# A change to a kernel

A Trainium2 kernel in raw Bass. Each change is traced through the code before it is run; then its result is given, and at the end why.

## The inputs

From the reference program:

~~~python
D_MODEL = 1024
BATCH = 1
SEQ = 256
DEPTH = 2
N_A = DEPTH // 2
N_B = DEPTH - N_A
N_DENSE = (DEPTH + 1) // 2
N_MOE = DEPTH // 2
GLA_HEADS = 4
GLA_DK = D_MODEL // 2 // GLA_HEADS
GLA_DV = D_MODEL // GLA_HEADS
GLA_QK = GLA_HEADS * GLA_DK
GLA_V = GLA_HEADS * GLA_DV
GLA_GATE_RANK = 16
GLA_GATE_NORM = 16.0
GLA_CHUNK = 64
GLA_IN = 2 * GLA_QK + GLA_V + GLA_GATE_RANK + GLA_V
SB_HEADS = 8
SB_HEAD_DIM = D_MODEL // SB_HEADS
SB_BLOCK = 128
FFN_DIM = 2816
N_EXPERTS = 8
TOP_K = 2
EXPERT_DIM = 3584
RMS_EPS = 1e-6
HEAD_DIM = 64
A_HEADS = 16
A_WIDTH = A_HEADS * HEAD_DIM
DILATED_PAIRS = ((128, 1), (512, 4), (2048, 16))
B_HEADS = D_MODEL // (2 * HEAD_DIM)
B_QK_WIDTH = 2 * B_HEADS * HEAD_DIM
B_V_DIM = 2 * HEAD_DIM
B_WIDTH = B_HEADS * B_V_DIM
IN_WIDTHS = (A_WIDTH, A_WIDTH, A_WIDTH, A_WIDTH,
             B_QK_WIDTH, B_QK_WIDTH, B_WIDTH, B_WIDTH,
             D_MODEL, D_MODEL)
IN_TOTAL = sum(IN_WIDTHS)
ROPE_THETA = 500000.0
ROPE_DIM = HEAD_DIM // 4
def setup_inputs(seed=0):
    out = dict(first_inputs(seed))
    for name, value in second_inputs(seed + 1).items():
        if name != "x":
            out[name + "_2"] = value
    return out
def setup_inputs(seed=0):
    import zlib
    import numpy as np
    out = dict(_drawn_inputs(seed))
    spreads = {}
    factors = {'norm_w_2': 3.996, 'lambda_k1_2': 3.127, 'subln_w_2': 8.0}
    for name, (base, spread) in spreads.items():
        noise = np.random.default_rng([zlib.crc32(name.encode()), seed]).standard_normal(out[name].shape)
        drawn = base * np.exp(spread * noise) if base else spread * noise
        out[name] = jnp.asarray(drawn.astype(out[name].dtype))
    for name, factor in factors.items():
        out[name] = (out[name] * factor).astype(out[name].dtype)
    return out
~~~

## The kernel

This version passes the check below. Parts that the changes do not touch are left out, as marked.

~~~python
import math
from contextlib import ExitStack, nullcontext
import concourse.bass as bass
from concourse import mybir
F32 = mybir.dt.float32
F32R = mybir.dt.float32r
I32 = mybir.dt.int32
ALU = mybir.AluOpType
ACT = mybir.ActivationFunctionType
AX = mybir.AxisListType.X
P = 128
D = 1024
S = 256
TT = S // P
# ... lines 15 to 23 left out
N_EXPERTS, EXPERT_DIM = 8, 3584
N_PAIRS = N_EXPERTS // 2
FC = 256
FFN_STEPS = FFN_DIM // FC
MOE_STEPS = EXPERT_DIM // FC
CAP = P
A_H, A_HD = 16, 64
B_H, B_HD = 8, 64
NEG = -1e30
SLOT = 4 * 512
SPLIT = 3
# ... lines 35 to 80 left out
class Stream:
# ... lines 82 to 90 left out
        self.last = {}
# ... lines 92 to 110 left out
        self.last[name] = n
# ... lines 112 to 131 left out
    def round_tile(self, act, place, memory, landed, value, before, first_half=None):
# ... lines 133 to 138 left out
        self.nc.scalar.activation(self.high[:, place, FIRST], memory[:, FIRST], ACT.Copy).then_inc(self.rounded_first, 1)
        if first_half is not None:
            act.wait_ge(landed, value)
        self.nc.scalar.activation(self.high[:, place, SECOND], memory[:, SECOND], ACT.Copy).then_inc(self.rounded, 1)
# ... lines 143 to 161 left out
def matmul3(nc, out, x, w, start, stop, **more):
    nc.tensor.matmul(out, x[0], w[0], start=start, stop=False, **more)
    nc.tensor.matmul(out, x[0], w[1], start=False, stop=False, **more)
    return nc.tensor.matmul(out, x[1], w[0], start=False, stop=stop, **more)
class Core:
    pass
def build(nc, I, out, stop=None, cap=CAP):
    with ExitStack() as ctx:
        K = Core()
        K.nc, K.I, K.ctx, K.cap = nc, I, ctx, cap
        K.block = ctx.enter_context(nc.Block())
        def sb(name, shape, dt=F32):
            return room(ctx, nc, name, shape, dt)
        K.h = sb("h", [P, TT, D])
        K.xT = (sb("xT_high", [P, KC, S], F32R), sb("xT_low", [P, KC, S], F32R))
        K.xn = sb("xn", [P, TT, D])
        K.ring = sb("ring", [P, RING, SLOT])
        high, low = sb("w_high", [P, SPLIT, SLOT], F32R), sb("w_low", [P, SPLIT, SLOT], F32R)
        K.consts = sb("consts_sb", [P, N_CONST])
        K.gains = sb("gains_sb", [P, N_GAINS])
        K.stat, K.sums, K.sums2 = sb("stat", [P, 4, TT]), sb("sums", [P, 2, TT]), sb("sums_again", [P, 2, TT])
        K.rstd, K.rstd1 = sb("rstd", [P, TT]), sb("rstd_first", [P, TT])
        K.bank = [ctx.enter_context(nc.psum_tensor(f"bank{i}", [P, 512], F32)) for i in range(8)]
        K.W = Stream(nc, ctx, "w_", high, low)
        K.s_x00, K.s_x01, K.s_half, K.s_x1, K.s_ident, K.s_consts, K.s_out = (ctx.enter_context(nc.semaphore(n)) for n in ("x_loaded_00", "x_loaded_01", "first_half_landed", "x_loaded_1", "ident_loaded", "consts_loaded", "out_stored"))
        K.mm, K.evac_act, K.evac_dve = (Sem(nc, ctx, n) for n in ("matmul", "evac_act", "evac_dve"))
        K.norm = {n: Sem(nc, ctx, n) for n in ("sumsq", "var", "std", "rstd", "xT_psum", "xT_high", "xT_low", "rowed", "sumsq2", "chain_norm", "std2",
                                               "h_scaled", "scaled_first", "scaled")}
        K.norm["chain"] = K.norm["chain_norm"]
        K.wr = tuple(sb("route_w_" + n, [P, KC, N_EXPERTS], F32R) for n in ("high", "low"))
        K.s_wr_high, K.s_wr_low = (ctx.enter_context(nc.semaphore("route_w_" + n)) for n in ("rounded", "rest"))
        K.gains_twice = sb("gains_twice", [P, KC])
        K.s_twice = ctx.enter_context(nc.semaphore("gains_twice"))
        K.w_router = sb("w_router", [P, KC, N_EXPERTS])
        K.s_router = ctx.enter_context(nc.semaphore("moe_router_loaded"))
        K.s_rows = ctx.enter_context(nc.semaphore("rows_loaded"))
        K.s_rowed = ctx.enter_context(nc.semaphore("rows_times_norm"))
        K.row_of_norm, K.row_last = sb("row_of_norm", [P, D]), sb("row_last", [P, D])
        K.lam_in = sb("lam_in", [P, 2, 4, B_HD])
        K.sems = {}
        for n in (
            "roped", "roped_b", "qk_turned", "q_out", "k_out", "score", "masked", "exp", "weights", "turned", "pT", "values", "silu",
# ... lines 204 to 206 left out
        K.hy = K.sems
        K.const = lambda name: K.consts[:, C_AT[name][0]:C_AT[name][0] + C_AT[name][1]]
        K.ident = K.const("ident")
        K.slots = [(i, K.ring[:, i, :]) for i in range(RING)]
        before_hybrid = ctx.enter_context(ExitStack())
        wide = room(before_hybrid, nc, "ring_wide", [P, RING_WIDE - RING, SLOT], F32)
        K.slots_wide = K.slots + [(RING + i, wide[:, i, :]) for i in range(RING_WIDE - RING)]
# ... lines 214 to 281 left out
def plan_proj(K, name, n, slots, head=False, given=0):
# ... lines 283 to 292 left out
    I, wide = K.I, K.slots_wide
    K.t_gla = plan_proj(K, "gla_in_tiles", 6, wide, True)
    K.t_gla_out = plan_proj(K, "gla_out_tiles", 2, wide, True)
    K.t_ffn = {u: K.W.plan(wide, tile_parts(I["ffn_tiles"][i])) for i, u in enumerate(step_order(FFN_STEPS))}
    K.t_sb = [K.W.plan(wide, tile_parts(I["sb_in_tiles"][2 * SB_BLOCKS[j][0] + half])) for j, half in tile_order(6, True)]
    K.t_sb_out = plan_proj(K, "sb_out_tiles", 2, wide, True)
# ... lines 299 to 304 left out
class Turn:
    def __init__(self, K, targets, banks, ready):
        self.K, self.targets, self.banks, self.ready, self.nt = K, targets, banks, ready, len(targets)
# ... lines 308 to 321 left out
        K = self.K
# ... lines 323 to 330 left out
    def act(self, act, n):
        K = self.K
        for j, (_, dst) in enumerate(self.targets):
            for t in range(TT):
# ... lines 335 to 338 left out
                for c in range(4):
                    last = K.nc.scalar.activation(self.piece(dst[0], n, t, c), K.bank[self.banks[n][t]][:, c * P:(c + 1) * P], ACT.Copy,
# ... lines 341 to 343 left out
        K = self.K
# ... lines 345 to 352 left out
    def squares(self, act, n, scratch=None):
        K = self.K
        for t in range(TT):
            act.wait_ge(*self.ready(n, t))
            cols = slice(512 * n, 512 * (n + 1))
            K.nc.scalar.activation(K.xn[:, t, cols] if scratch is None else scratch[t][:], K.h[:, t, cols], ACT.Square, accum_out=K.sums[:, n, t:t + 1]).then_inc(K.norm["sumsq"].sem, 1)
# ... lines 359 to 362 left out
    def late(self, dve):
# ... lines 364 to 366 left out
        self.K.nc.vector.scalar_tensor_tensor(out=self.K.stat[:, 0, :], in0=self.K.sums[:, 0, :], scalar=EPS * D, in1=self.K.sums[:, 1, :],
                                              op0=ALU.add, op1=ALU.add).then_inc(self.K.norm["var"].sem, 1)
# ... lines 369 to 374 left out
class LastNorm(Turn):
# ... lines 376 to 382 left out
        K = self.K
# ... lines 384 to 390 left out
    def scale_first(self, act):
        K = self.K
        for n in range(2):
            self.wait(act, "rowed", 2 * n + 1)
            cols = slice(512 * n, 512 * (n + 1))
            K.nc.scalar.activation(K.h[:, 0, cols], K.h[:, 0, cols], ACT.Copy, scale=K.rstd[:, 0:1]).then_inc(K.norm["scaled_first"].sem, 1)
    def scale_second(self, dve):
        K = self.K
        self.wait(dve, "rowed", 2)
        K.nc.vector.tensor_scalar(K.h[:, 1, 0:512], K.h[:, 1, 0:512], K.rstd[:, 1:2], None, ALU.mult).then_inc(K.norm["scaled"].sem, 1)
        K.nc.vector.scalar_tensor_tensor(out=K.h[:, 1, 512:D], in0=K.h[:, 1, 512:D], scalar=K.rstd[:, 1:2], in1=self.row[:, 512:D],
                                         op0=ALU.mult, op1=ALU.mult).then_inc(K.norm["scaled"].sem, 1)
class TurnTwice(Turn):
# ... lines 404 to 411 left out
        K = self.K
# ... lines 413 to 417 left out
    def squares_again(self, act, n):
        K = self.K
        for t in range(TT):
            self.wait(act, "rowed", 2 * n + t + 1)
            cols = slice(512 * n, 512 * (n + 1))
            K.nc.scalar.activation(K.xn[:, t, cols], K.h[:, t, cols], ACT.Square, accum_out=K.sums2[:, n, t:t + 1]).then_inc(K.norm["sumsq2"].sem, 1)
    def inverse(self, dve):
        K, n = self.K, 0
# ... lines 426 to 441 left out
        K = self.K
# ... lines 443 to 458 left out
    def late(self, dve):
        K = self.K
# ... lines 461 to 467 left out
def project(K, blocks, lhs, dst=None, head=None, tail=None, lhs_ready=(), target=lambda j: 0):
# ... lines 469 to 478 left out
    with nullcontext(K.block) as block:
# ... lines 480 to 504 left out
        def _(act):
# ... lines 506 to 508 left out
            for v, (j, half) in enumerate(order):
# ... lines 510 to 517 left out
                if half == 1 and not add:
                    act.wait_ge(K.mm.sem, K.mm.at(j + 1))
                    nc.scalar.activation(dst(j, 0), K.bank[(2 * j) % 4][:], ACT.Copy, scale=K.rstd[:, 0:1]).then_inc(K.evac_act.sem, 1)
                W.prepare(act, "act", first + v + 1 + SPLIT)
        @block.vector
        def _(dve):
# ... lines 524 to 526 left out
            for v, (j, half) in enumerate(order):
# ... lines 528 to 532 left out
                if head and v == 4:
                    head.late(dve)
# ... lines 535 to 557 left out
        last = matmul3(nc, bank[:], tuple(x[:, kk, t * P:(t + 1) * P] for x in lhs), W.operand(place, slice(k * 512, (k + 1) * 512)),
                       start=(kk == 0), stop=(kk == KC - 1))
    return last
def transposes(nc, K, bank, srcs, width=P):
    for j, src in enumerate(srcs):
        last = nc.tensor.transpose(bank[:, j * width:(j + 1) * width], src, K.ident)
    return last
def gla(K, head):
    nc, W, B = K.nc, K.W, K.bank
# ... lines 567 to 570 left out
    with ExitStack() as ctx:
        def sb(name, shape):
            return room(ctx, nc, name, shape, F32)
# ... lines 574 to 601 left out
        pair = lambda b: b[:].rearrange("p (h s) -> p h s", h=2)
        quad = lambda b: b[:].rearrange("p (h s) -> p h s", h=4)
        heads = lambda g: (2 * g, 2 * g + 1)
        ev = Sems(K, ("w_lr_high", "w_lr_low", "diag", "rows_psum", "rows", "lr", "lrT", "sigmoid", "z", "ln", "b", "exp", "end", "endexp", "qk_turned", "qd", "turned", "pT", "score", "masked", "values_out", "state", "silu",
# ... lines 606 to 620 left out
        with nullcontext(K.block) as block:
# ... lines 622 to 629 left out
            def _(pe):
# ... lines 631 to 655 left out
                def gate():
# ... lines 657 to 718 left out
                gate()
# ... lines 720 to 764 left out
            def _(act):
# ... lines 766 to 773 left out
                def block_out(j):
                    act.wait_ge(K.mm.sem, K.mm.at(j + 1))
                    nc.scalar.activation(U[:, 0, 512 * j:512 * (j + 1)], B[(2 * j) % 4][:], ACT.Copy, scale=K.rstd[:, 0:1]).then_inc(K.evac_act.sem, 1)
                def ke_out(g):
                    act.wait_ge(ev["turned"], ev.at("turned", g + 1))
                    nc.scalar.activation(kend[:, :, 2 * P * g:2 * P * (g + 1)], pair(B[5 + 2 * g]), ACT.Copy).then_inc(ev["pT"], 1)
                def squares(g, t):
                    act.wait_ge(ev["values"], ev.at("values", out_index(g, t)))
                    for hd in heads(g):
                        nc.scalar.activation(K.xn[:, t, hd * GLA_DV:(hd + 1) * GLA_DV], pair(B[O_BANK[g, t]])[:, hd % 2, :], ACT.Square,
                                             accum_out=stat_at(0, g, t, hd % 2)).then_inc(ev["squared"], 1)
# ... lines 785 to 787 left out
                def silu(g):
                    projected(act, 4 + g)
                    x = U[:, :, 512 * (4 + g):512 * (5 + g)]
                    nc.scalar.activation(x, x, ACT.Silu).then_inc(ev["silu"], 1)
                def y_high(g, t):
                    act.wait_ge(ev["ogT"], ev.at("ogT", out_index(g, t)))
                    act.wait_ge(W.used, 11 + g)
                    for c in range(2):
                        ins = nc.scalar.activation(K.xT[0][:, 4 * g + c:4 * g + 4:2, t * P:(t + 1) * P], quad(B[YT_BANK[g, t]])[:, c:4:2, :], ACT.Copy,
# ... lines 797 to 805 left out
                nc.scalar.activation(w_lr3[0][:], w_lr[:], ACT.Copy).then_inc(ev["w_lr_high"], 1)
# ... lines 807 to 811 left out
                nc.scalar.activation(rows[:], B[5][0:GLA_RANK, 0:S], ACT.Copy).then_inc(ev["rows"], 1)
# ... lines 813 to 836 left out
                silu(0)
# ... lines 838 to 844 left out
                silu(1)
# ... lines 846 to 852 left out
            def _(dve):
# ... lines 854 to 884 left out
                def normed(g):
                    dve.wait_ge(ev["head_std"], ev.at("head_std", g + 1))
                    then(nc.vector.reciprocal(stat(3, g), stat(2, g)))
                    dve.wait_ge(ev["silu"], ev.at("silu", g + 1))
# ... lines 889 to 989 left out
        ev.close(exp=2, z=1, ln=1, silu=2, values=4, oT_high=4, head_var=2, head_std=2, squared=8, score=2, qk_turned=4, yb=8, out=3,
                 chain=4, chain_b=2, turned=2, pT=2, masked=2, values_out=6, sigmoid=1, merged=4)
    return tail
def ffn(K, head):
    nc, W, B = K.nc, K.W, K.bank
    N, first = FFN_STEPS, W.taken
    W.taken += 3 * N
    number = K.t_ffn
    with ExitStack() as ctx:
        sg = room(ctx, nc, "ffn_silu", [P, 2, TT, FC], F32)
        hid = room(ctx, nc, "ffn_hidden", [P, 2, TT, FC], F32)
        hT = [room(ctx, nc, "ffn_hiddenT_" + n, [P, 2, 2, S], F32R) for n in ("high", "low")]
        f = Sems(K, dict(gu="score", silu="silu", hid="masked", tp="turned", high="q_out", hT="k_out", down="values", added="product"))
# ... lines 1003 to 1005 left out
        with nullcontext(K.block) as block:
# ... lines 1007 to 1010 left out
            def _(pe):
                def gate_up(c, half):
                    tile = number["guB" if half else "guA", c]
                    for t in range(TT):
                        if c == 0:
                            head.operand(pe, half, t)
                        elif half == 0:
                            pe.wait_ge(f["hid"], f.at("hid", 2 * (c - 1) + t + 1))
# ... lines 1019 to 1025 left out
                def turn(c):
                    pe.wait_ge(f["hid"], f.at("hid", 2 * c + 2))
                    if c >= 2:
                        pe.wait_ge(f["hT"], f.at("hT", c - 1))
                    transposes(nc, K, B[6 + c % 2], [hid[:, c % 2, t, part * P:(part + 1) * P] for part in range(2) for t in range(TT)]).then_inc(f["tp"], 1)
                def down(c, groups, last_group):
                    tile = number["dn", c]
                    pe.wait_ge(f["hT"], f.at("hT", c + 1))
                    for n, t in groups:
                        for part in range(2):
                            if (n, t) == (0, 0):
                                pe.wait_ge(W.split if part else W.split_first, tile + 1)
                            last = matmul3(nc, B[2 * t + n][:], tuple(x[:, c % 2, part, t * P:(t + 1) * P] for x in hT),
                                           W.operand(tile % SPLIT, slice(part * D + n * 512, part * D + (n + 1) * 512)),
                                           start=(c == 0 and part == 0), stop=(c == N - 1 and part == 1))
                        if c == N - 1 and (n, t) != (1, 1):
# ... lines 1042 to 1045 left out
                for c in range(N):
# ... lines 1047 to 1050 left out
                    if 0 < c < N - 1:
                        down(c - 1, both, True)
                down(N - 2, both[:2], False)
                turn(N - 1)
                down(N - 2, both[2:], True)
                down(N - 1, both[:3], False)
                tail.pe(pe, 0)
                down(N - 1, both[3:], True)
            @block.scalar
            def _(act):
                def high_turned(c):
# ... lines 1062 to 1064 left out
                    nc.scalar.activation(hT[0][:, c % 2, :, :].rearrange("p f s -> p (f s)"), B[6 + c % 2][:], ACT.Copy).then_inc(f["high"], 1)
# ... lines 1066 to 1071 left out
                for c in range(N):
# ... lines 1073 to 1075 left out
                    for t in range(TT):
# ... lines 1077 to 1080 left out
                        if c >= 2:
                            act.wait_ge(f["hid"], f.at("hid", 2 * (c - 2) + t + 1))
                        nc.scalar.activation(sg[:, c % 2, t, :], B[4 + t][:, 0:FC], ACT.Silu, scale=K.rstd[:, t:t + 1]).then_inc(f["silu"], 1)
                    W.prepare(act, "act", number["guB", c] + 1 + SPLIT)
                    if 0 < c < N - 1:
                        W.prepare(act, "act", number["dn", c - 1] + 1 + SPLIT)
                high_turned(N - 1)
                W.prepare(act, "act", number["dn", N - 2] + 1 + SPLIT)
# ... lines 1089 to 1091 left out
            def _(dve):
# ... lines 1093 to 1096 left out
                def add(n, t):
                    if n and t:
                        dve.wait_ge(W.used, number["dn", N - 1] + 1)
# ... lines 1100 to 1109 left out
                for c in range(N):
# ... lines 1111 to 1113 left out
                    for t in range(TT):
                        dve.wait_ge(f["silu"], f.at("silu", 2 * c + t + 1))
                        if c >= 2:
                            dve.wait_ge(f["tp"], f.at("tp", c - 1))
                        nc.vector.scalar_tensor_tensor(out=hid[:, c % 2, t, :], in0=B[4 + t][:, FC:2 * FC], scalar=K.rstd[:, t:t + 1],
                                                       in1=sg[:, c % 2, t, :], op0=ALU.mult, op1=ALU.mult).then_inc(f["hid"], 1)
                    W.prepare(dve, "dve", number["guB", c] + 1 + SPLIT)
                    if 0 < c < N - 1:
                        W.prepare(dve, "dve", number["dn", c - 1] + 1 + SPLIT)
                low_turned(N - 1)
                add(0, 0)
                add(0, 1)
                W.prepare(dve, "dve", number["dn", N - 2] + 1 + SPLIT)
# ... lines 1127 to 1129 left out
    f.close(gu=N, silu=2 * N, hid=2 * N, tp=N, high=N, hT=N, down=3, added=4)
    return tail
def stick_breaking(K, head):
    nc, B, W = K.nc, K.bank, K.W
# ... lines 1134 to 1138 left out
    with ExitStack() as ctx:
        def sb(name, shape):
            return room(ctx, nc, name, shape, F32)
# ... lines 1142 to 1163 left out
        with nullcontext(K.block) as block:
# ... lines 1165 to 1284 left out
            def _(act):
                def tiles(upto):
                    W.prepare(act, "act", first + upto)
                def block_out(j):
                    act.wait_ge(K.mm.sem, K.mm.at(j + 1))
                    nc.scalar.activation(dst(j, 0), B[(2 * j) % 4][:], ACT.Copy, scale=K.rstd[:, 0:1]).then_inc(K.evac_act.sem, 1)
                def take_q(i):
                    act.wait_ge(e["turned"], e.at("turned", 2 * i + 1))
                    nc.scalar.activation(qT[:, 2 * i:2 * i + 2, :].rearrange("p h s -> p (h s)"), B[5][:], ACT.Copy).then_inc(e["q_out"], 1)
# ... lines 1294 to 1307 left out
                def o_high(i):
                    act.wait_ge(e["values"], e.at("values", i + 1))
                    nc.scalar.activation(oT[0][:, 2 * i:2 * i + 2, :].rearrange("p h s -> p (h s)"), B[VALUES_BANK[i]][:], ACT.Copy).then_inc(e["oT_high"], 1)
# ... lines 1311 to 1359 left out
                nc.scalar.activation(K.wr[0][:], K.w_router[:], ACT.Copy).then_inc(K.s_wr_high, 1)
# ... lines 1361 to 1478 left out
def pair_tile(K, pair, u):
    return K.I["moe_tiles"][bass.ds(pair, 1), u].rearrange("e p n -> (e p) n")
class ExpertSems:
    def __init__(self, nc, ctx, prefix, stream, first, value, scattered_before):
        (self.sel, self.gath, self.xh, self.xg, self.silu, self.hid, self.tp, self.hh, self.hT, self.ya, self.yv, self.gps,
         self.gst, self.sc, self.add, self.half) = (
            ctx.enter_context(nc.semaphore(prefix + n)) for n in
            ("chosen", "gathered", "x_rounded", "x", "silu", "hidden", "hiddenT_psum", "hiddenT_rounded", "hiddenT", "y_act",
             "y_dve", "gateT_psum", "gateT", "scattered", "added", "y_half"))
# ... lines 1488 to 1491 left out
def moe(K, head):
    nc, W, B = K.nc, K.W, K.bank
    E, N, PAIRS = N_EXPERTS, MOE_STEPS, N_PAIRS
    STEPS = 2 * N
    order = step_order(STEPS)
    PER = len(order)
    number = {u: i for i, u in enumerate(order)}
    assert PER % MOE_RING == 0 and PER % SPLIT == 0
    with ExitStack() as ctx:
        def sb(name, shape, dt=F32):
            return room(ctx, nc, "moe_" + name, shape, dt)
# ... lines 1503 to 1512 left out
            per_slot[name] = per_slot.get(name, 0) + 16
        with nullcontext(K.block) as block:
            @block.sync
            def _(sync):
                sync.wait_ge(W.used, K.t_sb_out[0] + 3)
                W.issue(sync, W.cursor["dve"])
        posm = sb("slot_of", [P, TT, E + 2])
        gate = sb("gate", [P, TT, E + 2])
        table = sb("table", [1, E + 1], I32)
# ... lines 1522 to 1527 stand in the diff
        hid = sb("hidden", [P, 2, FC])
        hT = (sb("hiddenT_high", [P, 2, 2 * P], F32R), sb("hiddenT_low", [P, 2, 2 * P], F32R))
        y = (sb("y_high", [P, D], F32R), sb("y_low", [P, D], F32R))
        G = ExpertSems(nc, K.ctx, "moe_", W, first, lambda u, n: (W.landing[run0[u][1]], n * per_slot[run0[u][1]] + run0[u][2]), lambda n, q: n or q)
        slot_numbers = K.const("slots")
        def make_sel(dve, G, pair, slot_numbers):
            for q in range(2):
                for t in range(TT):
                    ins = nc.vector.tensor_scalar(sel[:, t, q * P:(q + 1) * P], slot_numbers, posm[:, t, bass.ds(pair * 2 + q, 1)], None, ALU.is_equal)
            ins.then_inc(G.sel, 1)
        GATHERED = (2, 3, 7, 6)
        def gather(pe, G, n, turned, by_rows=False):
            pe.wait_ge(G.sel, n + 1)
            if by_rows:
                for odd in range(2):
                    for t in range(TT):
                        pe.wait_ge(K.s_xn, t + 1)
                        for g, b in enumerate(GATHERED):
                            for i in range(2):
                                last = nc.tensor.matmul(B[b][:, odd * 2 * P:(odd + 1) * 2 * P], rows[i][:, t, (2 * g + odd) * P:(2 * g + odd + 1) * P],
                                                        sel[:, t, :], start=((i, t) == (0, 0)), stop=((i, t) == (1, 1)))
# ... lines 1549 to 1551 left out
            for g, b in enumerate(GATHERED):
                if g == 3 and turned is not None:
                    pe.wait_ge(G.hT, turned)
                for k in (2 * g, 2 * g + 1):
                    parts = [(i, t) for t in range(TT) for i in range(2)]
                    for i, t in parts:
                        last = nc.tensor.matmul(B[b][:, (k % 2) * 2 * P:(k % 2 + 1) * 2 * P], rows[i][:, t, k * P:(k + 1) * P], sel[:, t, :],
# ... lines 1559 to 1562 left out
        def gathered_act(act, G, n):
            for g, b in enumerate(GATHERED):
                act.wait_ge(G.gath, 4 * n + g + 1)
                nc.scalar.activation(pair_of(xg[0], g), B[b][:], ACT.Copy).then_inc(G.xh, 1)
# ... lines 1567 to 1570 left out
        def scatter(pe, G, m):
            pe.wait_ge(G.gst, m + 1)
            for b, t, half in SCATTERED:
                pe.wait_ge(G.yv, 2 * m + half + 1)
                for i in range(2):
                    last = nc.tensor.matmul(B[b][:], selT[:, t * P:(t + 1) * P], y[i][:, half * 512:(half + 1) * 512], start=(i == 0), stop=(i == 1))
                last.then_inc(G.sc, 1)
        def scattered(dve, G, m):
            for i, (b, t, half) in enumerate(SCATTERED):
                dve.wait_ge(G.sc, 4 * m + i + 1)
                hv = K.h[:, t, half * 512:(half + 1) * 512]
                nc.vector.tensor_tensor(hv, B[b][:], hv, ALU.add).then_inc(G.add, 1)
        route(K, posm, gate, table, rows, head, lambda dve: make_sel(dve, G, 0, slot_numbers[:, 0:P]))
        def round_tile(act, G, n, u):
            at = G.first + u
            G.stream.round_tile(act, at % SPLIT, run0[u % PER][0], *G.value(u % PER, n + u // PER), n * PER + (at - SPLIT + 1))
        def rest_of_tile(dve, G, n, u):
            at = G.first + u
            G.stream.rest_of_tile(dve, at % SPLIT, run0[u % PER][0], n * PER + (at + 1))
        def turn_bank(s):
            return B[4][:, 0:S] if s == STEPS - 1 else B[6][:, (s % 2) * S:(s % 2 + 1) * S]
        def pe_run(pe, G, n, pair, first_step, late):
            F = G.stream
            def gate_up(s, half):
                at = G.first + number["guB" if half else "guA", s]
                q = s // N
                if s == 0:
                    pe.wait_ge(G.xg, 4 * n + (4 if half else 2))
                elif half == 0 and s >= 2:
                    pe.wait_ge(G.hid, n * STEPS + s - 1)
                for k in range(4):
                    kk = 4 * half + k
                    if k % 2 == 0:
                        pe.wait_ge(F.split if k else F.split_first, n * PER + (at + 1))
# ... lines 1605 to 1607 left out
            def turn(s):
                pe.wait_ge(G.hid, n * STEPS + s + 1)
                transposes(nc, K, turn_bank(s), [hid[:, s % 2, f * P:(f + 1) * P] for f in range(2)]).then_inc(G.tp, 1)
            def down(s, halves=(0, 1)):
                at, c = G.first + number["dn", s], s % N
                pe.wait_ge(G.hT, n * STEPS + s + 1)
                for half in halves:
                    for f in range(2):
                        if half == 0:
                            pe.wait_ge(F.split if f else F.split_first, n * PER + (at + 1))
                        last = matmul3(nc, B[half][:], tuple(x[:, s % 2, f * P:(f + 1) * P] for x in hT),
                                       F.operand(at % SPLIT, slice(f * D + half * 512, f * D + (half + 1) * 512)),
                                       start=(c == 0 and f == 0), stop=(c == N - 1 and f == 1))
                    if half:
                        last.then_inc(F.used, 1)
                    elif c == N - 1:
                        last.then_inc(G.half, 1)
# ... lines 1625 to 1634 stand in the diff
                if s:
                    turn(s - 1)
                gate_up(s, 1)
                if s == 0:
                    first_step()
                if s == N + 1:
                    pe.wait_ge(G.hT, n * STEPS + N + 1)
                    scatter(pe, G, n * 2)
                if s == STEPS - 1 and late is None:
                    down(s - 1, (0,))
                    turn(s)
                    down(s - 1, (1,))
                elif s == STEPS - 1:
                    late()
# ... lines 1649 to 1652 left out
                if s % N == 2:
                    turn_sel(s // N)
            down(STEPS - 1)
        def act_run(act, G, n, last_tile, late):
            def used(kind, s):
                return n * PER + (G.first + number[kind, s] + 1)
            def split(u):
                if u + SPLIT < last_tile:
                    round_tile(act, G, n, u + SPLIT)
            def turned(s):
                act.wait_ge(G.tp, n * STEPS + s + 1)
                if s >= 2:
                    act.wait_ge(G.stream.used, used("dn", s - 2))
                nc.scalar.activation(hT[0][:, s % 2, :], turn_bank(s), ACT.Copy).then_inc(G.hh, 1)
            def finished(q):
# ... lines 1668 to 1674 stand in the diff
            for s in range(STEPS):
                if s == N + 1:
# ... lines 1677 to 1682 stand in the diff
                    act.wait_ge(G.hid, n * STEPS + s - 1)
                nc.scalar.activation(sg[:, s % 2, :], B[4 + s % 2][:, 0:FC], ACT.Silu).then_inc(G.silu, 1)
                if s == STEPS - 1 and late is None:
                    turned(s)
                split(number["guB", s])
                if s == STEPS - 1 and late is not None:
                    late()
                    turned(s)
                if s:
# ... lines 1692 to 1705 stand in the diff
                    nc.vector.scalar_tensor_tensor(out=y[1][:, cols], in0=B[half][:], scalar=slot_gate[:], in1=y[0][:, cols].bitcast(F32),
                                                   op0=ALU.mult, op1=ALU.subtract).then_inc(G.yv, 1)
            for s in range(STEPS):
                if s == N + 1:
                    finished(0)
                if s:
                    turned(s - 1)
                split(number["guA", s])
                if s == 0:
# ... lines 1715 to 1720 stand in the diff
                nc.vector.tensor_tensor(hid[:, s % 2, :], sg[:, s % 2, :], B[4 + s % 2][:, FC:2 * FC], ALU.mult).then_inc(G.hid, 1)
                if s == STEPS - 1 and late is None:
                    turned(s)
                split(number["guB", s])
                if s == STEPS - 1 and late is not None:
                    late()
                    turned(s)
                if s:
# ... lines 1729 to 1736 stand in the diff
            split(number["dn", STEPS - 1])
        tail = TurnTwice(K, [(K.gains_twice, K.xT)], ((4, 5), (6, 7)), lambda n, t: (G.add, 4 * (E - 1) + 2 * n + t + 1), K.row_of_norm)
        overflows = {}
        W.taken += PER
        with nullcontext(K.block) as block:
            @block.sync
            def _(sync):
                def load(pair, u, src):
                    sync.wait_ge(W.split, pair * PER + (first + u - MOE_RING + 1))
                    sync.dma_start(run0[u][0], src).then_inc(W.landing[run0[u][1]], 16)
                W.issue(sync, first + PER)
# ... lines 1748 to 1750 left out
                for pair in range(1, PAIRS):
                    for u in range(PER):
# ... lines 1753 to 1756 left out
            def _(pe):
                gather(pe, G, 0, None, True)
                overflows["PE"] = overflowing(K, pe, table)
                for pair in range(PAIRS):
                    pe_run(pe, G, pair, pair, lambda: scatter(pe, G, pair * 2 - 1) if pair else None, (lambda: gather(pe, G, pair + 1, pair * STEPS + STEPS - 1)) if pair < PAIRS - 1 else None)
# ... lines 1762 to 1764 left out
            def _(act):
# ... lines 1766 to 1769 left out
                for pair in range(PAIRS):
                    act_run(act, G, pair, *((PER + SPLIT, lambda: gathered_act(act, G, pair + 1)) if pair < PAIRS - 1 else (PER + 1, None)))
                act.wait_ge(K.s_twice, 1)
                tail.act(act, 0)
            @block.vector
            def _(dve):
                W.prepare(dve, "dve", first + 1)
                gathered_dve(dve, G, 0)
                overflows["DVE"] = overflowing(K, dve, table)
# ... lines 1779 to 1785 stand in the diff
                dve.wait_ge(K.s_rows, 176)
                dve.wait_ge(K.s_twice, 1)
                tail.dve(dve, 0)
        for name, n in per_slot.items():
            W.landed[name] += n * (PAIRS - 1)
        for u in order[:SPLIT]:
            W.landed[run0[number[u]][1]] += 16
        W.taken = len(W.tiles) + PER * (PAIRS - 1)
        W.tiles += [None] * (PER * (PAIRS - 1) + 1)
# ... lines 1795 to 1800 left out
        moe_overflow(K, tail, overflows, table, order, number, slots, run0, lambda dve, G, pair: make_sel(dve, G, pair, slot_numbers[:, P:2 * P]),
                     gather, gathered_act, gathered_dve, scatter, scattered, round_tile, rest_of_tile, pe_run, act_run, dve_run)
# ... lines 1803 to 1806 left out
def moe_overflow(K, tail, overflows, table, order, number, slots, run0, make_sel, gather, gathered_act, gathered_dve, scatter, scattered,
                 round_tile, rest_of_tile, pe_run, act_run, dve_run):
    nc, PAIRS, PER = K.nc, N_PAIRS, len(order)
# ... lines 1810 to 1819 left out
    G = ExpertSems(nc, K.ctx, "over_", F, 0, lambda u, n: (F.landing[run0[u][1]], n * per_slot[run0[u][1]] + landed[u]), lambda n, q: q)
    def each(eng, some, body, after):
        with eng.If(some > 0):
            with eng.Fori(0, PAIRS) as pair:
                more = eng.value_load(table[0:1, bass.ds(pair, 1)], min_val=0, max_val=1)
                n = eng.value_load(table[0:1, bass.ds(pair + PAIRS, 1)], min_val=0, max_val=3)
                with eng.If(more > 0):
                    body(pair, n)
            after()
    with nullcontext(K.block) as block:
        @block.sync
        def _(sync):
            def body(pair, n):
# ... lines 1833 to 1835 left out
                for u, (kind, c) in enumerate(order):
                    if u >= MOE_RING:
                        sync.wait_ge(F.split, n * PER + (u - MOE_RING + 1))
# ... lines 1839 to 1860 left out
        def _(act):
            def body(pair, n):
# ... lines 1863 to 1865 left out
                act_run(act, G, n, PER, None)
                act.wait_ge(finished, n + 1)
                act.sem_inc(left, 1)
            def after():
                act.wait_ge(again_landed, 16 * SPLIT)
                for u in range(SPLIT):
                    nc.scalar.activation(F.high[:, (K.W.taken + u) % SPLIT, :], run0[u][0], ACT.Copy).then_inc(again_high, 1)
                for t in range(TT):
                    act.wait_ge(again_landed, 16 * SPLIT + t + 1)
                    for c in range(4):
                        last = nc.scalar.activation(tail.piece(K.xT[0], 0, t, c), K.bank[tail.banks[0][t]][:, c * P:(c + 1) * P], ACT.Copy,
                                                    scale=tail.gain(0, 0, c))
                    last.then_inc(again_high, 1)
            each(act, overflows["ACT"], body, after)
        @block.vector
        def _(dve):
            def body(pair, n):
                make_sel(dve, G, pair)
# ... lines 1884 to 1890 stand in the diff
            def after():
                for u in range(SPLIT):
                    dve.wait_ge(again_high, u + 1)
                    nc.vector.tensor_tensor(F.low[:, (K.W.taken + u) % SPLIT, :], run0[u][0], F.high[:, (K.W.taken + u) % SPLIT, :].bitcast(F32), ALU.subtract).then_inc(again_low, 1)
                for t in range(TT):
                    dve.wait_ge(again_high, SPLIT + t + 1)
                    for c in range(4):
                        last = nc.vector.scalar_tensor_tensor(out=tail.piece(K.xT[1], 0, t, c), in0=K.bank[tail.banks[0][t]][:, c * P:(c + 1) * P],
                                                              scalar=tail.gain(0, 0, c), in1=tail.piece(K.xT[0], 0, t, c).bitcast(F32),
                                                              op0=ALU.mult, op1=ALU.subtract)
                    last.then_inc(again_low, 1)
            each(dve, overflows["DVE"], body, after)
def route(K, posm, gate, table, rows, head, choose):
    nc, B, E = K.nc, K.bank, N_EXPERTS
    with ExitStack() as ctx:
        def sb(name, shape):
            return room(ctx, nc, "route_" + name, shape, F32)
# ... lines 1908 to 1917 left out
        s_mm, s_ch, s_d, s_ex, s_high, s_xn, v, K.s_table = (K.ctx.enter_context(nc.semaphore("route_" + n)) for n in
                                         ("matmuls", "chosen", "shifted", "exp", "rows_high", "rows", "chain", "table"))
        K.s_xn = s_xn
        with nullcontext(K.block) as block:
# ... lines 1922 to 1948 left out
            def _(act):
# ... lines 1950 to 1954 left out
                for t in range(TT):
                    nc.scalar.activation(rows[0][:, t, :], K.xn[:, t, :], ACT.Copy, scale=K.rstd[:, t:t + 1]).then_inc(s_high, 1)
# ... lines 1957 to 1959 left out
            def _(dve):
# ... lines 1961 to 1970 left out
                then(nc.vector.memset(gate[:], 0.0))
# ... lines 1972 to 1980 left out
                nc.vector.tensor_tensor(ahead[:], other, own, ALU.is_gt)
# ... lines 1982 to 2002 left out
                nc.vector.tensor_tensor(gate[:, :, 0:E], ex[:], st[:, 2, :].unsqueeze(2).broadcast_to([P, TT, E]), ALU.mult)
                halves = ct[:, 0, :].rearrange("p (n q) -> p n q", q=2)
                now, ones, sums, less = (ct[:, i, 0:N_PAIRS] for i in range(1, 5))
                then(nc.vector.tensor_scalar(ct[:, 0, :], B[1][0:1, 2 * E:3 * E], float(K.cap), None, ALU.is_gt))
# ... lines 2007 to 2019 left out
    K.t_before_a, K.t_beside_a, K.t_beside_b = blocks[:a], blocks[a:b], blocks[b:]
    for n in range(12):
        K.W.plan(K.slots, tile_parts(K.I[f"hy{layer}_tiles"][40 + n]))
class Beside:
    def __init__(self, K, blocks, dst, banks, lhs=None, unscaled=()):
        self.K, self.first, self.n, self.dst, self.banks, self.unscaled = K, K.W.taken, len(blocks), dst, banks, unscaled
# ... lines 2026 to 2030 left out
        K, W, j, half = self.K, self.K.W, v // 2, v % 2
# ... lines 2032 to 2039 left out
    def act(self, act, v):
        K, j = self.K, v // 2
        if v % 2:
            act.wait_ge(K.mm.sem, K.mm.at(j + 1))
            K.nc.scalar.activation(self.dst(j, 0), self.banks[0][:], ACT.Copy,
# ... lines 2045 to 2047 left out
        K, j = self.K, v // 2
# ... lines 2049 to 2069 left out
def hybrid(K, layer, head):
    nc, B, W = K.nc, K.bank, K.W
# ... lines 2072 to 2077 left out
        K.W.slot = 0
# ... lines 2079 to 2090 left out
    with ExitStack() as ctx:
        attention = ctx.enter_context(ExitStack())
        def sb(name, shape, dt=F32, ctx=attention):
            return room(ctx, nc, f"hy{layer}_{name}", shape, dt)
# ... lines 2095 to 2124 left out
        def take_q(act, dst, g, n, bank):
            wait(act, "qk_turned", 2 * n + 1)
            nc.scalar.activation(dst(2, 2 * g), B[bank][:], ACT.Copy).then_inc(E["q_out"].sem, 1)
# ... lines 2128 to 2147 left out
        with nullcontext(K.block) as block:
# ... lines 2149 to 2215 left out
            def _(act):
# ... lines 2217 to 2221 left out
                def out(h):
# ... lines 2223 to 2225 left out
                    nc.scalar.activation(pT[:, h % 2, :], B[1][:, 0:W3], ACT.Copy).then_inc(E["pT"].sem, 1)
                for i in range(-1, STEPS_A - 1):
# ... lines 2228 to 2235 left out
                    if i in SILU_AT:
# ... lines 2237 to 2240 left out
                        nc.scalar.activation(sec(z), sec(z), ACT.Silu).then_inc(E["silu"].sem, 1)
# ... lines 2242 to 2246 left out
            def _(dve):
# ... lines 2248 to 2251 left out
                def mask(h):
# ... lines 2253 to 2255 left out
                    for t, cols in PARTS:
                        nc.vector.tensor_tensor_reduce(out=sc[:, h % 2, 0, cols], in0=B[SCORE_BANK[h % 2]][:, cols], in1=K.const("dilneg")[:, cols],
                                                       scale=-(A_HD ** -0.5), scalar=3e38, op0=ALU.add, op1=ALU.min,
                                                       accum_out=nm[:, h % 2, 0, t:t + 1]).then_inc(E["masked"].sem, 1)
                def weigh(h):
                    if h >= 2:
                        wait(dve, "turned", h - 1)
                    for t, cols in PARTS:
                        wait(dve, "exp", 2 * h + t + 1)
                        ins = nc.vector.tensor_tensor_reduce(out=pc[:, h % 2, cols], in0=sc[:, h % 2, 0, cols], in1=K.const("dilcount")[:, cols],
                                                             scale=1.0, scalar=0.0, op0=ALU.mult, op1=ALU.add, accum_out=den[:, t, h:h + 1])
                        if t == 0:
                            chain(ins)
                    ins.then_inc(E["weights"].sem, 1)
# ... lines 2270 to 2276 left out
                def gated(g):
                    wait(dve, "first_out", 2 * g + 2)
                    wait(dve, "silu", 1)
# ... lines 2280 to 2287 left out
                for i in range(-1, STEPS_A - 1):
# ... lines 2289 to 2292 left out
                    if 0 <= i - 1 < A_H:
                        weigh(i - 1)
# ... lines 2295 to 2302 left out
                    if i == LAM_AT - 1:
                        dve.wait_ge(K.s_rows, 160)
                        for j in range(2):
                            nc.vector.tensor_tensor_reduce(out=lam_in[:, 2 * j, :], in0=lam_in[:, 2 * j, :], in1=lam_in[:, 2 * j + 1, :], scale=1.0,
                                                           scalar=0.0, op0=ALU.mult, op1=ALU.add, accum_out=lam[:, j:j + 1]).then_inc(E["lam_dot"].sem, 1)
# ... lines 2308 to 2327 left out
        close(roped=1, roped_b=1, qk_turned=2 * KC, q_out=KC, k_out=KC, score=A_H, masked=2 * A_H, exp=2 * A_H, weights=A_H, turned=A_H,
              pT=A_H, values=A_H, silu=2, first_out=4, ya=4, lam_dot=2, lam_exp=1, lam=1)
# ... lines 2330 to 2344 left out
        def weigh_heads(dve, chain, g, std):
            wait(dve, "head_std", std)
            chain(nc.vector.reciprocal(group(3, g), group(2, g)))
            wait(dve, "silu", 0)
# ... lines 2349 to 2354 left out
        with nullcontext(K.block) as block:
# ... lines 2356 to 2400 left out
            def _(act):
                def exp(h):
                    for m in range(2):
                        for t, cols in PARTS:
                            wait(act, "masked", 4 * h + 2 * m + t + 1)
                            nc.scalar.activation(sc[:, h % 2, m, cols], sc[:, h % 2, m, cols], ACT.Exp, bias=nm[:, h % 2, m, t:t + 1],
                                                 scale=-1.0, accum_out=den2[:, h % 2, m, t:t + 1]).then_inc(E["exp"].sem, 1)
                def out(h):
# ... lines 2409 to 2411 left out
                    nc.scalar.activation(pT[:, h % 2, :], B[2][:, 0:W3], ACT.Copy).then_inc(E["pT"].sem, 1)
                def square(h):
# ... lines 2414 to 2416 left out
                    for t in range(TT):
                        nc.scalar.activation(squares[:, 2 * (h % 4) + t, :], ob[:, t, h * P:(h + 1) * P], ACT.Square,
                                             accum_out=hs[:, 0, t * B_H + h:t * B_H + h + 1]).then_inc(E["squared"].sem, 1)
                squares = rope_tmp[:].rearrange("p (n c) -> p n c", c=P)
                for i in range(STEPS_B):
# ... lines 2422 to 2427 left out
                    if i in YA_AT:
                        j = YA_AT[i]
                        wait(act, "qk_turned", j + 1)
                        nc.scalar.activation(cols(ya[0], j), flat(B[5]), ACT.Copy).then_inc(E["q_out"].sem, 1)
# ... lines 2432 to 2437 left out
            def _(dve):
# ... lines 2439 to 2442 left out
                def mask(h):
                    if h >= 2:
                        wait(dve, "weights", h - 1)
                    for m in range(2):
                        wait(dve, "score", 2 * h + m + 1)
                        for t, cols in PARTS:
                            nc.vector.tensor_tensor_reduce(out=sc[:, h % 2, m, cols], in0=B[m][:, cols], in1=K.const("causal")[:, cols],
                                                           scale=-(B_HD ** -0.5), scalar=3e38, op0=ALU.add, op1=ALU.min,
                                                           accum_out=nm[:, h % 2, m, t:t + 1]).then_inc(E["masked"].sem, 1)
# ... lines 2452 to 2504 left out
        with nullcontext(K.block) as block:
# ... lines 2506 to 2554 left out
            def _(act):
                def high(dst, j, bank, n, **scale):
                    wait(act, "turned", n)
                    nc.scalar.activation(cols(dst[0], j), flat(B[bank]), ACT.Copy, **scale).then_inc(E["q_out"].sem, 1)
# ... lines 2559 to 2585 left out
            def _(dve):
# ... lines 2587 to 2606 left out
                for v, (name, n, half) in enumerate(tiles):
                    late = half and name != "pa"
                    if not late:
# ... lines 2610 to 2642 left out
                    if late:
# ... lines 2644 to 2744 left out
~~~

## The check

Each version is built for the chip and then run in the instruction-level simulator with its race detector on. The run must end, and the outputs must be finite and agree with the reference within bounds. A version can fail by a data race, a semaphore race, a deadlock, NaN or inf, wrong values, a read of memory that it has not written, or a refusal by the build. The simulator fills memory that was never written with NaN and refuses most reads of bytes that still belong to an earlier tile.

## Change 1, to the kernel above

~~~diff
--- before.py
+++ after.py
@@ -1522,6 +1522,8 @@
         sel = sb("sel", [P, TT, 2 * P], F32R)
         selT = sb("selT", [P, S], F32R)
         slot_gate = sb("slot_gate", [P, 1])
+        weighted = sb("sel_weighted", [P, TT, P])
+        summed = sb("gate_summed", [P, S])
         rows = (sb("rows_high", [P, TT, D], F32R), sb("rows_low", [P, TT, D], F32R))
         xg = (sb("x_high", [P, KC, 2 * P], F32R), sb("x_low", [P, KC, 2 * P], F32R))
         sg = sb("silu", [P, 2, FC])
@@ -1625,10 +1627,8 @@
             def turn_sel(q):
                 if G.scattered_before(n, q):
                     pe.wait_ge(G.add, n * 8 + 4 * q)
-                mine = sel[:, :, q * P:(q + 1) * P].bitcast(F32)
-                transposes(nc, K, B[7], [mine[:, t, :] for t in range(TT)])
-                for t in range(TT):
-                    last = nc.tensor.matmul(B[7][:, S:S + 1], mine[:, t, :], gate[:, t, bass.ds(pair * 2 + q, 1)], start=(t == 0), stop=(t == TT - 1))
+                pe.wait_ge(G.hid, n * STEPS + q * N + 2)
+                last = transposes(nc, K, B[7], [weighted[:, t, :] for t in range(TT)])
                 last.then_inc(G.gps, 1)
             for s in range(STEPS):
                 gate_up(s, 0)
@@ -1668,7 +1668,7 @@
                 act.wait_ge(G.half, n * 2 + q + 1)
                 if G.scattered_before(n, q):
                     act.wait_ge(G.sc, n * 8 + 4 * q)
-                act.wait_ge(G.gst, n * 2 + q + 1)
+                act.wait_ge(G.silu, n * STEPS + q * N + 4)
                 nc.scalar.activation(y[0][:, 0:512], B[0][:], ACT.Copy, scale=slot_gate[:]).then_inc(G.ya, 1)
                 act.wait_ge(G.stream.used, used("dn", q * N + N - 1))
                 nc.scalar.activation(y[0][:, 512:], B[1][:], ACT.Copy, scale=slot_gate[:]).then_inc(G.ya, 1)
@@ -1677,6 +1677,9 @@
                     finished(0)
                 if s:
                     turned(s - 1)
+                if s % N == 3:
+                    act.wait_ge(G.gst, n * 2 + s // N + 1)
+                    nc.scalar.activation(summed[:], B[7][:, 0:S], ACT.Copy, accum_out=slot_gate[:])
                 split(number["guA", s])
                 act.wait_ge(G.stream.used, used("guB", s))
                 if s >= 2:
@@ -1692,14 +1695,18 @@
                     split(number["dn", s - 1])
             finished(1)
             split(number["dn", STEPS - 1])
-        def dve_run(dve, G, n, last_tile, first_step, third_step, late):
+        def dve_run(dve, G, n, pair, last_tile, first_step, third_step, late):
             def split(u):
                 if u + SPLIT < last_tile:
                     rest_of_tile(dve, G, n, u + SPLIT)
             def turned(s):
                 dve.wait_ge(G.hh, n * STEPS + s + 1)
                 nc.vector.tensor_tensor(hT[1][:, s % 2, :], turn_bank(s), hT[0][:, s % 2, :].bitcast(F32), ALU.subtract).then_inc(G.hT, 1)
+            def weigh(q):
+                for t in range(TT):
+                    nc.vector.tensor_scalar(weighted[:, t, :], sel[:, t, q * P:(q + 1) * P].bitcast(F32), gate[:, t, bass.ds(pair * 2 + q, 1)], None, ALU.mult)
             def finished(q):
+                dve.wait_ge(G.silu, n * STEPS + q * N + 4)
                 for half in range(2):
                     cols = slice(512 * half, 512 * (half + 1))
                     dve.wait_ge(G.ya, n * 4 + 2 * q + half + 1)
@@ -1715,6 +1722,8 @@
                     first_step()
                 if s == N + 1:
                     scattered(dve, G, n * 2)
+                if s % N == 1:
+                    weigh(s // N)
                 dve.wait_ge(G.silu, n * STEPS + s + 1)
                 if s >= 2:
                     dve.wait_ge(G.tp, n * STEPS + s - 1)
@@ -1729,8 +1738,7 @@
                     split(number["dn", s - 1])
                 if s % N == 2:
                     dve.wait_ge(G.gps, n * 2 + s // N + 1)
-                    nc.vector.tensor_copy(selT[:], B[7][:, 0:S])
-                    nc.vector.tensor_copy(slot_gate[:], B[7][:, S:S + 1]).then_inc(G.gst, 1)
+                    nc.vector.tensor_scalar(selT[:], B[7][:, 0:S], 0.0, None, ALU.is_gt).then_inc(G.gst, 1)
                 if s == N + 2:
                     third_step()
             finished(1)
@@ -1779,7 +1787,7 @@
                 W.prepare(dve, "dve", first + SPLIT)
                 for pair in range(PAIRS):
                     more = pair < PAIRS - 1
-                    dve_run(dve, G, pair, PER + (SPLIT if more else 1), lambda: scattered(dve, G, pair * 2 - 1) if pair else None,
+                    dve_run(dve, G, pair, pair, PER + (SPLIT if more else 1), lambda: scattered(dve, G, pair * 2 - 1) if pair else None,
                             (lambda: make_sel(dve, G, pair + 1, slot_numbers[:, 0:P])) if more else lambda: None,
                             (lambda: gathered_dve(dve, G, pair + 1)) if more else None)
                 scattered(dve, G, E - 1)
@@ -1884,7 +1892,7 @@
                 for u in range(SPLIT):
                     rest_of_tile(dve, G, n, u)
                 gathered_dve(dve, G, n)
-                dve_run(dve, G, n, PER, lambda: None, lambda: None, None)
+                dve_run(dve, G, n, pair, PER, lambda: None, lambda: None, None)
                 scattered(dve, G, n * 2 + 1)
                 dve.wait_ge(G.add, n * 8 + 8)
                 dve.sem_inc(finished, 1)
~~~

### Trace

1. Hunks in order.
 - New SBUF tiles `weighted` [P, 2, 128] F32 and `summed` [P, 256] F32.
 - PE `turn_sel`: drops the transposes of `sel` and the gate matmuls into column `S` of `B[7]`. It now waits on `G.hid` and transposes `weighted` into `B[7][:, 0:256]`.
 - ACT `finished`: the wait on `G.gst` becomes one on `G.silu`.
 - ACT loop: at `s % N == 3` it waits on `G.gst` and copies `B[7]` into `summed`, with `accum_out=slot_gate[:]`.
 - `dve_run`: gains `pair` and `weigh(q)`; `finished` waits on `G.silu`.
 - DVE loop: `weigh` at `s % N == 1`.
 - DVE at `s % N == 2`: one `is_gt` writes `selT` and increments `G.gst`; the write of `slot_gate` goes.
 - Two callers pass `pair`.

2. Space. `weighted` is 2·128·4 = 1024 bytes per partition and `summed` 256·4 = 1024, so 2048 in all. `RING`, `N_CONST` and `MOE_RING` are left out, so the total cannot be formed. Growth is small; a remainder of doubt stays.

3. Call shapes. The signature is `(dve, G, n, pair, last_tile, first_step, third_step, late)`. The main call gives `dve, G, pair, pair, PER + ..., lambda, lambda, late`; the overflow call gives `dve, G, n, pair, PER, lambda, lambda, None`. Both have eight arguments in place. In the overflow, `pair` is the DVE's own loop value, and `make_sel` already indexes `posm` on that engine with `bass.ds(pair * 2 + q, 1)`, the same shape as the new `gate` operand.

4. Operand legality. `weigh` reads SBUF `sel` bitcast to F32 and a [P,1] F32 pointer scalar, all from partition 0, so the quadrant rule for SBUF inputs is not touched. `selT` reads one PSUM operand with an immediate and writes F32R in SBUF, just as `make_sel` writes F32R by `tensor_scalar`. The ACT copy reads PSUM and writes SBUF; the accumulator output is available to any function by the Trainium skill's page on ScalarE activation tables, which says it adds fp32 results along the free dim. All are F32, so no low-precision accumulation. `transposes` takes F32 sources with `K.ident`, as `hid` does.

5. Values. A slot row of the transposed `weighted` holds at most one nonzero, 1·gate. Its sum over 256 columns is therefore that gate, the same as the old matmul of `mine` with the gate. Is `selT` still the selection when the gate is zero or tiny? `gate` is `ex` times a per-token factor, positive for a chosen expert. If it underflowed to 0, `slot_gate` would be 0 as well and the row of `y` would be 0, so the lost 1 changes nothing. Empty slots give 0 in both. Does the accumulator start afresh at each use? `K.sums` is written by `accum_out` in `squares` with no clear printed; the lines left out cannot be checked, though the usage in the kernel is consistent with overwriting.

6. `weighted` from DVE to PE. N = 3584/256 = 14, STEPS = 28. `hid` increments once per step, so after step s it is 28n + s + 1. `weigh(0)` is issued at s=1 ahead of the `hid` write of s=1, which brings 28n+2; `turn_sel(0)` waits `n * STEPS + q * N + 2` = 28n+2. For q=1: s=15, value 28n+16, wait 28n+16. Exact. VectorE is strict FIFO, and a later held instruction starts only after the earlier ones have been fed; the multiplies precede `silu`'s wait and the `hid` multiply, so their completion ahead of it follows the queue order.

7. Reuse of `weighted`. `weigh(1)` at s=15 overwrites what `turn_sel(0)` read. DVE waited `G.gps` ≥ 2n+1 at s=2, and that increment sits on the last transpose. Pair n+1's `weigh(0)` follows the wait for 2n+2 at s=16. Ordered.

8. `sel` and `gate` on DVE: same-engine reads after writes need a wait, by the Trainium skill's VectorE page. `make_sel` increments `G.sel`; the PE `gather` waits it, ACT waits `G.gath`, and DVE takes its part in `gathered_dve` and later `hh`, all ahead of the `weigh` at s=1. So `sel` has landed. `gate` was written in `route` on the same queue, ahead of the `then` on `ct` there, which waits. In the other direction, `third_step` rewrites `sel` at s=N+2=16, after `weigh(1)` at s=15 and after the `gps` wait at s=16, whose producer waited for `hid` 28n+16. Closed by that chain.

9. `B[7]` readers. DVE reads it at s=2 and increments `gst` to 2n+1; ACT at s=3 waits `n * 2 + s // N + 1` = 2n+1, and at s=17 2n+2. The two reads cannot meet in the bank. Can PE write `B[7]` while ACT reads it? The next possible writers:
 - `scatter(2n)` at s=15, if `SCATTERED` (left out) names bank 7: it waits `yv`, which follows `ya`, which ACT issues in `finished(0)` after its read.
 - `turn_sel(1)` at s=16: waits `hid` 28n+16, which needs `silu` of s=15, behind the ACT read of s=3.
 - the late `gather` at s=27: `gate_up(27, 0)` waited `hid` 28n+26, so `silu` of s=25, behind the read at s=17.
 - `turn_bank` uses `B[6]` and `B[4]`.
None is concurrent.

10. `slot_gate`. ACT writes it at s=3, then issues the `silu` of s=3, the 28n+4th. `finished(0)` on ACT and DVE waits `n * STEPS + q * N + 4` = 28n+4; for q=1, 28n+18, the `silu` of s=17. Does anyone still read the old value when ACT overwrites it at s=17? DVE's `finished(0)` at s=15 precedes its `gst` increment at s=16, which ACT waited for. ACT's own reads at s=15 were earlier in its queue, and DVE had waited their `ya`. For the next pair, DVE's `finished(1)` precedes `gst` 2n+3. Both directions are ordered. The removed `gst` wait in `finished` is subsumed, since ACT waits the same value at s=3 or s=17.

11. Deadlock. ACT stops at s=3 for `gst` 2n+1. DVE must end s=2, which needs `gps`, hence PE through step 2. `turn(1)` there already needs `hid` 28n+2, so the new PE wait adds nothing. DVE's `turned(1)` needs ACT's `hh` from its step 2, already issued. ACT at s=3 first waits `tp` for step 2, given by PE in its step 3 after `hid` of s=2, which DVE issues before its `gps` wait; the tile for `guA` 3 is prepared three tiles earlier, in ACT's step 2. No cycle. At s=17 the same, with the `G.add` wait of `turn_sel(1)` met by `scattered(2n)` on DVE at s=15. The new `silu` waits are long met.

12. `selT` against the previous `scatter`: `gps` follows that scatter on PE, and DVE waits it before writing. `summed` is written by ACT alone, with many completed waits between the two writes, and is never read. Overflow uses its own `G` with the same arithmetic in `n`; `scattered_before` there is `q`, unaffected.

13. Weighing. No ordering gap, count error or illegal operand appears in the printed lines. What remains open is space (2 KiB) and `SCATTERED`. The riskiest new access is ACT's write of `slot_gate` and its later reads, closed by `act.wait_ge(G.gst, n * 2 + s // N + 1)` before it and the `G.silu` waits at +4 after it. The forecast is a pass.

Verdict before the run: it passes the check (chance of passing: 82 in 100).

### Result

The version passed the check. It also gave the right result on a Trainium2 chip.

## Why change 1 passed

A near version failed with a data race:

~~~text
PsumBankConflict: PSUM bank conflict (core 0): Activation READ(bank7) and the earlier DVE READ(bank7) both use PSUM bank 7, partitions 0-31, and nothing orders them: the earlier instruction is DVE instruction #435 and engine Activation is only synchronized with DVE instructions through #430.
[cut]
~~~

From that version to this one:

~~~diff
--- before.py
+++ after.py
@@ -1679,5 +1679,5 @@
                     turned(s - 1)
                 if s % N == 3:
-                    act.wait_ge(G.gps, n * 2 + s // N + 1)
+                    act.wait_ge(G.gst, n * 2 + s // N + 1)
                     nc.scalar.activation(summed[:], B[7][:, 0:S], ACT.Copy, accum_out=slot_gate[:])
                 split(number["guA", s])
~~~

The fragile place is bank 7 at `s % N == 3`. `turn_sel` leaves one PE result in `B[7]`, and two engines now read it: DVE writes `selT` from `B[7][:, 0:S]`, and ACT copies the same columns into `summed`. Both reads depend on the PE increment of `G.gps`, which alone sets no order between them.

The near version waited on `G.gps` in ACT. Its message names `Activation READ(bank7)` and an earlier `DVE READ(bank7)`, instruction #435, with ACT synchronized only through #430. Likely these are the copy into `summed` and the write of `selT`; the message does not quote the lines.

This version waits `act.wait_ge(G.gst, n * 2 + s // N + 1)`. `G.gst` is incremented by the `selT` instruction itself, so ACT starts after that read has completed. For n = 0 the waits are 1 at s = 3 and 2 at s = 17.

The rule comes from the message. The Trainium skill's PSUM page agrees: ScalarE and VectorE reads of one bank and quadrant together raise `PSUM_COLLISION`, on every measured execute. The near version on a chip is not run.

`slot_gate` is then guarded by the `G.silu` waits: ACT issues the silu of s = 3, the 28n+4th, after the copy, and `finished(0)` on ACT and on DVE waits for that count; `finished(1)` waits for 28n+18, the silu of s = 17.

The trace in hindsight. Step 9 decided it: the `gst` wait keeps the ACT and DVE reads of bank 7 apart, which is what the near run confirms.

Step 6 has false words: a held instruction starts after earlier ones "have been fed". The VectorE page says it starts only when every earlier Vector instruction has finished. The order of `weighted` before `hid` still passed.

Step 9's list of writers omits `scatter(pair * 2 - 1)` at s = 0; it waits `yv` of `finished(1)`, after ACT's read at s = 17, so it is ordered too if it uses bank 7.

Steps 5 and 11 rested partly on left-out lines (accumulator clearing, uniqueness of slots, `step_order`), and step 2 left space open; the pass settles these for the check, and the chip run gave right values.

To carry over. When a change gives a PSUM bank and quadrant a second reading engine, check that what the second reader waits for covers the first reader's own instruction, for example by an increment on it as here, since a shared wait on the producer leaves the two reads unordered.
